# A change to a kernel

A Trainium2 kernel in raw Bass. Each change is traced through the code before it is run; then its result is given, and at the end why.

## The inputs

From the reference program:

~~~python
D_MODEL = 2048
BATCH = 1
SEQ = 256
DEPTH = 1
D_MIX = D_MODEL
HG_DK = 128
HG_DV = 128
HG_WIDTH = D_MIX // 2
HG_HEADS = HG_WIDTH // HG_DV
HG_QK = HG_HEADS * HG_DK
GDN_DK = 128
GDN_DV = 128
GDN_WIDTH = D_MIX - HG_WIDTH
GDN_HEADS = GDN_WIDTH // GDN_DV
GDN_QK = GDN_HEADS * GDN_DK
CONV_K = 4
CHUNK = 64
D_FF = 4 * D_MODEL
N_MOD = 6
EPS = 1e-6
HG_COLS = 2 * HG_QK + 2 * HG_WIDTH
GDN_CONV_CH = 2 * GDN_QK + GDN_WIDTH
GDN_COLS = GDN_CONV_CH + GDN_WIDTH + 2 * GDN_HEADS
IN_COLS = HG_COLS + GDN_COLS
D_CONV = D_MODEL // 2
CONV_WIDTH = 3
N_HEADS = 16
N_KV_HEADS = 4
HEAD_DIM = 64
D_ATTN = N_HEADS * HEAD_DIM
D_KV = N_KV_HEADS * HEAD_DIM
WINDOW = 128
BLOCK = 128
ROPE_THETA = 10000.0
N_BRANCH = 2
D_FF_2 = 5632
SPLIT_SIZES = (D_CONV, D_CONV, D_CONV, D_ATTN, D_KV, D_KV, D_MODEL, D_MODEL)
SPLIT_POINTS = tuple(int(p) for p in np.cumsum(SPLIT_SIZES)[:-1])
D_IN_PROJ = int(sum(SPLIT_SIZES))
_drawn_inputs = setup_inputs
def setup_inputs(seed=0):
    out = dict(first_inputs(seed))
    for name, value in second_inputs(seed + 1).items():
        if name != "x":
            out[name + "_2"] = value
    return out
def setup_inputs(seed=0):
    import zlib
    import numpy as np
    out = dict(_drawn_inputs(seed))
    spreads = {}
    factors = {'post_mix_norm': 2.689,
     'pre_ffn_norm': 2.752,
     'post_ffn_norm': 2.962,
     'hg_norm': 3.445,
     'gdn_norm': 4.327,
     'norm_mix_g_2': 3.163,
     'b_gate_2': 8.0,
     'sink_logits_2': 64.0,
     'norm_ffn_g_2': 15.54,
     'ffn_conv_b_2': 15.13,
     'norm_final_g_2': 7.946}
    for name, (base, spread) in spreads.items():
        noise = np.random.default_rng([zlib.crc32(name.encode()), seed]).standard_normal(out[name].shape)
        drawn = base * np.exp(spread * noise) if base else spread * noise
        out[name] = __import__('jax').numpy.asarray(drawn.astype(out[name].dtype))
    for name, factor in factors.items():
        out[name] = (out[name] * factor).astype(out[name].dtype)
    return out
~~~

## The kernel

This version passes the check below. Parts that the changes do not touch are left out, as marked.

~~~python
from contextlib import ExitStack
import numpy as np
import concourse.bass as bass
from concourse import mybir
F32 = mybir.dt.float32
F32R = mybir.dt.float32r
U32 = mybir.dt.uint32
ALU = mybir.AluOpType
ACT = mybir.ActivationFunctionType
AX = mybir.AxisListType
P = 128
SEQ = 256
NT = SEQ // P
D = 2048
KT = D // P
CH = 512
# ... lines 17 to 22 stand in the diff
UN = GH * NT
LEVELS = 7
EPS = 1e-6
LOWEST = -87.0
FF1 = 4 * D
FF2 = 5632
AH, AKV, AD = 16, 4, 64
# ... lines 30 to 69 left out
GEMM = {}
_g = 0
for _name, _n in SECTIONS:
    GEMM[_name] = _g
    _g += _n
STEPS = GEMM["ffn"]
# ... lines 76 to 82 stand in the diff
          (("gdn", 1, "v"), HG_COLS + 2048 + CH, 1), (("gdn", 1, "gate"), HG_COLS + 3072 + CH, 2),
# ... lines 84 to 86 left out
BUFFER = {_name: _b for _name, _c, _b in CHUNKS}
KEPT = {_x[0]: (_n % 2, _n // 2 + 1) for _n, _x in enumerate(CHUNKS)}
def ada_steps():
    early = [9, 9, 10, 11, 13, 14, 14, 15, 16, 19, 20, 20, 21, 22, 22, 23, 24, 24, 25, 26, 26]
    late = [29, 29, 30, 30, 31, 31, 32, 33, 34, 36, 36]
    second = FIRST + GDN_STAGES
# ... lines 93 to 99 stand in the diff
ADA_AT = {n: [k for k in range(len(ADA_STEP)) if ADA_STEP[k] == n] for n in range(STEPS)}
# ... lines 101 to 108 left out
SECOND = ([("in", _c, 8) for _name, _c in IN2] + [("za", 0, 8), ("zb", 0, 8), ("za", 1, 8), ("zb", 1, 8), ("oa", 0, 4), ("oo", 0, 4)]
          + [("za", 2, 8), ("zb", 2, 8), ("oa", 1, 4), ("oo", 1, 4), ("za", 3, 8), ("zb", 3, 8), ("oa", 2, 4), ("oo", 2, 4),
             ("oa", 3, 4), ("oo", 3, 4)] + [("mix", _n, 8) for _n in range(4)])
TWO_STEPS = sum(_n for _x, _c, _n in SECOND)
TWO_AT, TWO_END, CHUNK_AT = [], {}, {}
for _k, (_x, _c, _n) in enumerate(SECOND):
# ... lines 115 to 120 stand in the diff
TILE = {}
# ... lines 122 to 142 left out
USES = {}
_u = [0, 0, 0]
for _name, _n in [("win", (8, 8, 0)), ("out", (4, 4, 0)), ("ffn", (33, 32, 15)),
                  ("two", (15, 14, 0)), ("ffn2", (33, 22, 11))]:
    USES[_name] = list(_u)
    _u = [a + b for a, b in zip(_u, _n)]
def two_blocks(nc, ins, consts, out, probe=None):
    a = ins
    with ExitStack() as ctx:
        def sem(name):
            return ctx.enter_context(nc.semaphore(name))
# ... lines 154 to 156 left out
        def at(name, shape, kb, dt=F32):
            n = 4 * int(np.prod(shape))
            assert kb * KB + n <= 207 * KB, (name, kb, n)
            return nc.alloc_sbuf_tensor_at(name, [P] + list(shape), dt, offset=BASE + int(kb * KB))
# ... lines 161 to 164 left out
        op_a = [at("op_a_hi", [KT, SEQ], 48, F32R), at("op_a_lo", [KT, SEQ], 64, F32R)]
# ... lines 166 to 172 left out
        X = at("X", [NT, D], 125)
        acc = at("acc", [2, D], 141)
        ada_raw = at("ada_raw", [2, 2 * CH], 125)
        acc_w = at("acc_w", [D], 133)
        chunks = [at(f"chunk{n}", [NT, CH], 141 + 4 * n) for n in range(5)]
        ada_raw_f = at("ada_raw_f", [2, 2 * CH], 80)
        gate_rows_f = at("gate_rows_f", [2, D], 88)
        acc_f = at("acc_f", [D], 141)
        XN = at("XN", [NT, D], 157)
        H32 = at("H32", [2, 4, SEQ], 173)
# ... lines 183 to 188 stand in the diff
        Y = at("Y", [NT, D], 189)
# ... lines 190 to 199 left out
        proj2 = at("proj2", [NT, 9 * CH], 141)
        at_t = [at(f"at_t{n}", [UN, P], 177 + 4 * n) for n in range(7)]
        op_c = [at("op_c_hi", [KT, SEQ], 141, F32R), at("op_c_lo", [KT, SEQ], 157, F32R)]
        z_t = [[at(f"z{x}{n}", [NT, CH], 177 + 8 * n + 4 * k) for k, x in enumerate("ab")] for n in range(2)]
# ... lines 204 to 210 stand in the diff
        fin_norm = at("fin_norm", [D], 141)
# ... lines 212 to 215 left out
        def col(name):
            for r, tile in enumerate(ROW_TILES):
                k = 0
                for what, n in tile:
                    if what == name:
                        return cols[:, r, k:k + n]
                    k += n
            raise KeyError(name)
        used = [0]
        def tiny(n):
            used[0] += n
            assert used[0] <= 256
# ... lines 228 to 234 stand in the diff
        gsm = at("gsm", [256], 205)
# ... lines 236 to 247 left out
        def pair(n):
            return bank[:, 2 * n:2 * n + 2, :]
        def side(n):
            return (n + (n >= TILE[("op1", 0, "t0")]) + (n >= TILE[("op3", 0, "t0")])) % 2
        def half(n):
            return bank[:, 6:8, :] if side(n) == 0 else bank[:, 4:6, :]
        def flat(n):
            return half(n).rearrange("p b n -> p (b n)")
        loaded = sem("loaded")
        rows_zeroed = sem("rows_zeroed")
        x_landed = sem("x_landed")
# ... lines 259 to 267 stand in the diff
        w_used = sem("w_used")
        taken = [sem(f"pair{n}_taken") for n in range(3)]
# ... lines 270 to 273 left out
        dve_step = sem("dve_step")
# ... lines 275 to 280 left out
        norm_src = sem("norm_src")
        rms_raw = sem("rms_raw")
        xn_ready = sem("xn_ready")
# ... lines 284 to 289 stand in the diff
            "ge", "gate", "sq", "ss", "rs", "on", "o", "hi", "lo")}
# ... lines 291 to 295 left out
        ff = {n: sem("ff_" + n) for n in ("act", "made", "hi", "lo", "zero")}
        att = {n: sem("att_" + n) for n in ("cv", "conv", "m", "hi", "lo", "kr", "qr", "kt", "qt", "s", "mx", "p", "pt",
# ... lines 298 to 304 stand in the diff
                self.eng, self.s, self.n = eng, s, 0
            def link(self, ins):
                ins.then_inc(self.s, 1)
                self.n += 1
                self.eng.wait_ge(self.s, self.n)
            def mark(self, ins):
                ins.then_inc(self.s, 1)
                self.n += 1
# ... lines 313 to 319 stand in the diff
                pass
            else:
                act.wait_ge(w_used, g + gj - RAW + 1)
            nc.scalar.activation(w_hi[:, gj % RAW], raw[:, j % RAW], ACT.Copy).then_inc(hi_ready, 1)
        def split_lo(dve, g, gj, j):
            dve.wait_ge(hi_ready, g + gj + 1)
            nc.vector.tensor_tensor(w_lo[:, gj % RAW], raw[:, j % RAW], w_hi[:, gj % RAW].bitcast(F32),
                                    ALU.subtract).then_inc(lo_ready, 1)
# ... lines 328 to 345 left out
        def chunk(pe, g, gj, op, kts, where, kt0=0):
# ... lines 347 to 361 left out
        KP = KT // PK
# ... lines 363 to 370 left out
        def two_uses(k):
            return USES["two"][k % 2] + k // 2
# ... lines 373 to 375 left out
        o_out = out[0].rearrange("(t p) d -> p t d", p=P)
# ... lines 377 to 392 left out
        ADA_BASE = 4 * KT
# ... lines 394 to 404 left out
        def _(sp):
# ... lines 406 to 434 left out
            for n in range(STEPS):
# ... lines 436 to 443 left out
                if n == HG_FIRST + GROUPS * HG_STAGES + 2:
                    sp.wait_ge(hg["lo"], GROUPS)
                    sp.dma_start(gate_rows[:, 0], bcast(a["b_ada"][0, 2 * D:3 * D], D)).then_inc(late, 16)
                    sp.dma_start(gate_rows[:, 1], bcast(a["post_mix_norm"][0], D)).then_inc(late, 16)
# ... lines 448 to 454 stand in the diff
            for k in range(a0, a0 + 2):
# ... lines 456 to 501 left out
            sp.dma_start(fin_norm[:], bcast(a["norm_final_g_2"], D)).then_inc(late, 16)
# ... lines 503 to 512 stand in the diff
            def tile_free(n):
                if reader[side(n)] is not None:
                    pe.wait_ge(*reader[side(n)])
# ... lines 516 to 518 left out
            def units(n, fn, s, value, count=UN):
                tile_free(n)
                for u in range(count):
                    mm = fn(u, flat(n)[:, u * P:(u + 1) * P])
                tile_done(mm, n, s, value)
            def turned(o, src):
                return nc.tensor.transpose(o, src, ident)
# ... lines 526 to 541 left out
            pe.wait_ge(ada_used, 2 * KT)
# ... lines 543 to 559 stand in the diff
            QE, KE = [QE0, QE1], [KE0, KE1]
# ... lines 561 to 723 left out
            def gate_sums(name, q, src, ada, done):
                pe.wait_ge(ada_used, ada)
                for h in range(2):
                    n = TILE[(name, 0, q + str(h))]
                    tile_free(n)
                    for b in range(2):
                        mm = mul(half(n)[:, b], ones[:], src[:, (2 * h + b) * CH:(2 * h + b + 1) * CH])
                    tile_done(mm, n, gt_ready, done + h)
# ... lines 732 to 745 left out
            for n in range(STEPS):
# ... lines 747 to 753 left out
                else:
# ... lines 755 to 757 left out
                    if k == 0 and c % 4 == 0:
                        s = gd if c < 4 else hg
                        pe.wait_ge(s["hi"], GROUPS)
                        pe.wait_ge(s["lo"], GROUPS)
# ... lines 762 to 768 stand in the diff
# ... lines 769 to 774 left out
            def up_turning(g, where, turn):
                for j in range(KP):
# ... lines 777 to 785 stand in the diff
                        between()
                    pe.wait_ge(taken[x], u_ff[x] + 2 * i + c // 2 + (x == 0))
                    chunk(pe, g, gj + 2 * c, of(hid), 4, pair(x))
# ... lines 789 to 796 left out
            down(0, g0 + 8, KP, lambda: turn_hidden(1))
# ... lines 798 to 805 stand in the diff
# ... lines 806 to 870 left out
            for n in range(TWO_STEPS):
# ... lines 872 to 880 left out
                elif x == "mix":
                    op = of(op_c)
                    if c == 0:
                        pe.wait_ge(gate["lo"], j // 2 + 1)
                else:
                    op = of(op_a)
# ... lines 887 to 896 stand in the diff
# ... lines 897 to 939 left out
        def _(act):
            st = Steps(act, act_step)
            def take(n):
                act.wait_ge(made, n + 1)
            def f(dst, src, func, s=None, **kw):
                ins = nc.scalar.activation(dst, src, func, **kw)
                return ins if s is None else ins.then_inc(s, 1)
# ... lines 947 to 959 left out
            def rms(src, junk, *waits):
                for w in waits:
                    act.wait_ge(*w)
                for t in range(NT):
                    st.link(f(junk[:], src[:, t], ACT.Square, accum_out=sq_sum[:, t:t + 1]))
                st.link(f(r_a, sq_sum, ACT.Ln, scale=1.0 / D, bias=eps))
                f(rstd, r_a, ACT.Exp, rms_raw, scale=-0.5)
            def round_rows(k, g):
# ... lines 968 to 975 stand in the diff
            f(ab_hi[:], ab_raw[:], ACT.Copy, gd["ab_hi"])
# ... lines 977 to 1148 left out
            def keep(c):
# ... lines 1150 to 1152 left out
                f(chunks[CHUNKS[c][2]][:], pair(c % 2), ACT.Copy, taken[c % 2])
# ... lines 1154 to 1171 stand in the diff
                    split_hi(act, s, k, g, k)
                    if k in hooks:
                        hooks[k]()
# ... lines 1175 to 1182 left out
            def round_hidden(i, g):
                act.wait_ge(ff["made"], i + 1)
# ... lines 1185 to 1191 stand in the diff
                if first:
                    hooks[2] = lambda: relu_up(0, g0)
                hi_pieces(s0 - 8 + 16 * i, g, 16, hooks)
# ... lines 1195 to 1205 stand in the diff
                yield
# ... lines 1207 to 1242 left out
            def stages():
# ... lines 1244 to 1248 left out
                yield from conv_stages()
# ... lines 1250 to 1256 stand in the diff
                act.wait_ge(taken[k % 2], two_uses(k) + 1)
                f(z[:], z[:], ACT.Sigmoid, gate["e"])
# ... lines 1259 to 1269 stand in the diff
                    keep_in(k)
                k = TWO_END.get(n - 2)
                if k is not None and SECOND[k][0] in ("za", "zb"):
                    gate_sigmoid(k)
# ... lines 1274 to 1289 stand in the diff
                    act.wait_ge(f2["lo"], i)
                f(sga[:], cva[:], ACT.Silu, f2["e"])
            def round_hidden2(i, g, op=hid2):
                act.wait_ge(f2["h"], i + 1)
# ... lines 1294 to 1300 stand in the diff
                         19: lambda: take_up(i, 1, g + 16), 20: lambda: silu_up(i)}
# ... lines 1302 to 1309 left out
                ffn2_turn(i)
# ... lines 1311 to 1317 stand in the diff
            st = Steps(dve, dve_step)
            def take(n):
                dve.wait_ge(made, n + 1)
# ... lines 1321 to 1324 left out
            def tt(out_, x, y, op, s=None):
                ins = v.tensor_tensor(out_, x, y, op)
                return ins if s is None else ins.then_inc(s, 1)
# ... lines 1328 to 1346 left out
            def add_ada(kt, src, dst, first=False):
                if first:
                    v.tensor_scalar(dst, src, kt, None, ALU.mult).then_inc(ada_used, 1)
                else:
# ... lines 1351 to 1376 stand in the diff
                    n = TILE[(name, 0, f"t{q}")]
                    take(n)
                    if q >= 2:
                        dve.wait_ge(op_lo, 4 * k + q - 1)
# ... lines 1381 to 1396 stand in the diff
                kt, q = n % KT, n // KT
# ... lines 1398 to 1653 left out
            def gate_row(name, q, dst, rows_, landed_late):
                dve.wait_ge(late, landed_late)
                for h in range(2):
                    n = TILE[(name, 0, q + str(h))]
                    take(n)
                    part = slice(1024 * h, 1024 * (h + 1))
# ... lines 1660 to 1665 stand in the diff
# ... lines 1666 to 1669 left out
                for g in range(GROUPS):
# ... lines 1671 to 1677 stand in the diff
                dve.wait_ge(taken[c % 2], USES["out"][c % 2] + c // 2)
# ... lines 1679 to 1709 stand in the diff
                tt(dst[:, :, CH * c:CH * (c + 1)], dst[:, :, CH * c:CH * (c + 1)], pair(x), ALU.add, taken[x])
            def low_hidden(i):
                dve.wait_ge(ff["hi"], i + 1)
                tt(hid[1][:].rearrange("p k n -> p (k n)"), flat(0), hid[0][:].rearrange("p k n -> p (k n)").bitcast(F32),
                   ALU.subtract, ff["lo"])
            s0, g0 = GEMM["ffn"], GEMM["ffn"]
            lows(g0, KP, {}, 2)
# ... lines 1717 to 1723 stand in the diff
# ... lines 1724 to 1738 left out
# ... lines 1739 to 1751 stand in the diff
                k = CHUNK_AT[("in", c)]
                dve.wait_ge(taken[k % 2], two_uses(k) + 1)
# ... lines 1754 to 1856 left out
                    tt(part[1], tile(M), part[0].bitcast(F32), ALU.subtract, att["lo"])
# ... lines 1858 to 1865 left out
            def gate_in(k, x, n):
                y = int(x == "zb")
# ... lines 1868 to 1875 stand in the diff
                            .index(("zb" if y else "za", n)))
                dve.wait_ge(gate["made"], n)
# ... lines 1878 to 1898 left out
# ... lines 1899 to 1912 stand in the diff
# ... lines 1913 to 1921 left out
                for j in range(4):
                    ins = v.scalar_tensor_tensor(out=dst[:, j, 1:], in0=src[:, j, :SEQ - 1], scalar=at_(taps_f[0], j),
# ... lines 1924 to 1926 left out
                for j in range(4):
                    ins = v.scalar_tensor_tensor(out=dst[:, j, :SEQ - 1], in0=src[:, j, 1:], scalar=at_(taps_f[2], j),
# ... lines 1929 to 1938 left out
            def ffn2_turn(i, first=False):
# ... lines 1940 to 1948 left out
                else:
# ... lines 1950 to 1969 stand in the diff
# ... lines 1970 to 2018 left out
    arrays, ins = {}, {}
# ... lines 2020 to 2022 left out
        ins[name] = nc.dram_tensor(f"in_{name}", x.shape, mybir.dt.from_np(x.dtype), kind="ExternalInput").ap()
# ... lines 2024 to 2029 left out
~~~

## The check

Each version is built for the chip and then run in the instruction-level simulator with its race detector on. The run must end, and the outputs must be finite and agree with the reference within bounds. A version can fail by a data race, a semaphore race, a deadlock, NaN or inf, wrong values, a read of memory that it has not written, or a refusal by the build. The simulator fills memory that was never written with NaN and refuses most reads of bytes that still belong to an earlier tile.

## Change 1, to the kernel above

~~~diff
--- before.py
+++ after.py
@@ -17,6 +17,7 @@
 PK = 2
 RAW = 4
 EARLY = 8
+EARLY_USES = 4
 HEADS = 8
 GH = 4
 GROUPS = HEADS // GH
@@ -76,7 +77,7 @@
 FIRST = 27
 GDN_STAGES, HG_STAGES = 37, 19
 HG_FIRST = FIRST + GROUPS * GDN_STAGES
-GT_STEP = STEPS - 2
+GT_STEP = STEPS - 11
 CHUNKS = [(("gdn", 0, "q"), HG_COLS, 0), (("gdn", 0, "k"), HG_COLS + 1024, 1), (("gdn", 0, "v"), HG_COLS + 2048, 2),
           (("gdn", 0, "gate"), HG_COLS + 3072, 3),
           (("gdn", 1, "q"), HG_COLS + CH, 4), (("gdn", 1, "k"), HG_COLS + 1024 + CH, 0),
@@ -93,7 +94,7 @@
     shift = [2 * n + 2 for n in range(11)] + [FIRST + k for k in early]
     scale = [FIRST + k for k in late] + [second + k for k in early]
     gate = ([second + k for k in late] + [HG_FIRST + HG_STAGES * g + k for g in range(GROUPS) for k in (0, 0, 11, 14, 15, 16, 18)]
-            + [HG_FIRST + GROUPS * HG_STAGES + k for k in (1, 3, 5, 8, 11, 13, 15)])
+            + [HG_FIRST + GROUPS * HG_STAGES + k for k in (0, 1, 3, 4, 6, 7, 8)])
     assert len(shift) == len(scale) == len(gate) == 2 * KT
     return shift + scale + gate
 ADA_STEP = ada_steps()
@@ -115,6 +116,7 @@
     TWO_AT += [(_k, _j) for _j in range(_n)]
     TWO_END[len(TWO_AT) - 1] = _k
     CHUNK_AT[(_x, _c)] = _k
+SECOND_LAST = len(SECOND) - 1
 ATT_STEP = 25
 CONV_STEP = 74
 TURN_STEP = {_n + 4: SECOND[_k][1] for _n, _k in TWO_END.items() if SECOND[_k][0] == "oo"}
@@ -183,6 +185,9 @@
         X_T = at("X_T", [KT, SEQ], 173)
         junk = at("junk", [D], 64)
         junk_y = at("junk_y", [D], 149)
+        junk_2 = at("junk_2", [CH], 177)
+        junk_3 = at("junk_3", [CH], 185)
+        XO = at("XO", [NT, D], 189)
         Y1 = at("Y1", [NT, D], 48)
         X0 = at("X0", [NT, D], 64)
         gate_rows = at("gate_rows", [2, D], 173)
@@ -204,7 +209,7 @@
         ma = at("ma", [2, NT, CH], 197)
         gbias = [at(f"gbias{n}", [2, CH], 193 - 20 * n) for n in range(2)]
         hid2 = [at("hid2_hi", [4, SEQ], 157, F32R), at("hid2_lo", [4, SEQ], 161, F32R)]
-        hid2_end = [at("hid2_end_hi", [4, SEQ], 185, F32R), at("hid2_end_lo", [4, SEQ], 189, F32R)]
+        hid2_end = [at("hid2_end_hi", [4, SEQ], 149, F32R), at("hid2_end_lo", [4, SEQ], 153, F32R)]
         up_a, up_g = at("up_a", [NT, CH], 165), at("up_g", [NT, CH], 169)
         cva, cvg = at("cva", [4, SEQ], 173), at("cvg", [4, SEQ], 177)
         sga = at("sga", [4, SEQ], 181)
@@ -228,7 +233,8 @@
             return small[:, used[0] - n:used[0]]
         c_act, scale_m, shift_m, scale_f, shift_f = (tiny(KT) for _ in range(5))
         lb, one_lb, tmp16 = tiny(HEADS), tiny(HEADS), tiny(KT)
-        sq_sum, rstd, r_a, r_ms, r_b, r_n = (tiny(NT) for _ in range(6))
+        sq_sum, rstd, r_a, r_ms, r_b, r_n, r_two, r_three = (tiny(NT) for _ in range(8))
+        parts = tiny(4 * NT).rearrange("p (t c) -> p t c", t=NT)
         eps = tiny(1)
         hsum, hrstd = tiny(UN), tiny(UN)
         k_mx, k_nm, k_sum, k_es, k_rd = (tiny(8) for _ in range(5))
@@ -259,9 +265,9 @@
         late = sem("late")
         ab_landed = sem("ab_landed")
         landed = [sem(f"landed{n}") for n in range(RAW)]
-        early_landed = [sem(f"early_landed{n}") for n in range(EARLY)]
+        ada_landed = [sem(f"ada_landed{n}") for n in range(2)]
+        early_landed = landed[:2] + ada_landed + [sem(f"early_landed{n}") for n in range(4, EARLY)]
         xt_ready = sem("xt_ready")
-        ada_landed = [sem(f"ada_landed{n}") for n in range(2)]
         ada_used = sem("ada_used")
         hi_ready = sem("hi_ready")
         lo_ready = sem("lo_ready")
@@ -284,6 +290,9 @@
         h32_ready = sem("h32_ready")
         op_hi = sem("op_hi")
         op_lo = sem("op_lo")
+        sq_part = sem("sq_part")
+        sq_ready = sem("sq_ready")
+        r_ready = sem("r_ready")
         stored = sem("stored")
         hg = {n: sem("hg_" + n) for n in (
             "zero", "q", "e", "f", "lf", "d", "exp", "qe", "ke", "pred", "kd", "kde", "qde", "kh", "qd", "kht", "s1",
@@ -298,7 +307,7 @@
                                             "es", "pv")}
         gate = {n: sem("gate_" + n) for n in ("e", "m", "made", "hi", "lo")}
         f2 = {n: sem("f2_" + n) for n in ("made", "cva", "cvg", "e", "h", "hi", "lo", "sum")}
-        fin = {n: sem("fin_" + n) for n in ("out",)}
+        fin = {n: sem("fin_" + n) for n in ("out", "rest")}
         block = ctx.enter_context(nc.Block())
         class Steps:
             def __init__(self, eng, s):
@@ -313,7 +322,7 @@
             def wait(self):
                 self.eng.wait_ge(self.s, self.n)
         def raw_landed(eng, s, j):
-            eng.wait_ge(landed[j % RAW], 4 * (s + j - j % RAW) + 16)
+            eng.wait_ge(landed[j % RAW], (16 * EARLY_USES if j % RAW < 2 else 0) + 4 * (s + j - j % RAW) + 16)
         def split_hi(act, s, j, g, gj):
             raw_landed(act, s, j)
             if isinstance(g, int) and g + gj < RAW:
@@ -448,7 +457,7 @@
             s, g = GEMM["ffn"], GEMM["ffn"]
             for k in range(KP):
                 load_w("ffn", s, g, k, w_piece(w_ff1, PK * k, 0))
-            sp.wait_ge(norm_src, 1)
+            sp.wait_ge(norm_src, NT)
             sp.dma_start(gate_rows_f[:, 0], bcast(a["b_ada"][0, 5 * D:6 * D], D)).then_inc(late, 16)
             sp.dma_start(gate_rows_f[:, 1], bcast(a["post_ffn_norm"][0], D)).then_inc(late, 16)
             a0 = 3 * 2 * KT
@@ -503,10 +512,12 @@
             for c in range(4):
                 for k in range(2):
                     load_w("ffn2", s + 256, g + 256, 2 * c + k, w_piece(w_dn, FF2 // P - 4 + PK * k, CH * c))
-            for t in range(NT):
-                sp.wait_ge(fin["out"], t + 1)
-                sp.dma_start(o_out[:, t], XN[:, t]).then_inc(stored, 16)
-            sp.wait_ge(stored, 16 * NT)
+            for h in range(2):
+                for t, s in ((0, fin["out"]), (1, fin["rest"])):
+                    part = slice(D // 2 * h, D // 2 * (h + 1))
+                    sp.wait_ge(s, h + 1)
+                    sp.dma_start(o_out[:, t, part], XO[:, t, part]).then_inc(stored, 16)
+            sp.wait_ge(stored, 16 * 2 * NT)
         @block.tensor
         def _(pe):
             reader = [None, None]
@@ -543,17 +554,22 @@
             column_sums(TILE[("mod", 0, "sh")], acc[:, 0], 1)
             pe.wait_ge(ada_used, 4 * KT)
             column_sums(TILE[("mod", 0, "sc")], acc[:, 1], 2)
-            def turn_rows(name, k):
-                pe.wait_ge(xn_ready, 2 * k + 2)
-                for q in range(4):
-                    n = TILE[(name, 0, f"t{q}")]
-                    units(n, lambda u, o: turned(o, XN[:, u % NT, (4 * q + u // NT) * P:(4 * q + u // NT + 1) * P]),
-                          h32_ready, 4 * k + q + 1)
+            def turn_normed(q):
+                pe.wait_ge(xn_ready, 3 + q)
+                n = TILE[("op1", 0, f"t{q}")]
+                units(n, lambda u, o: turned(o, XN[:, u % NT, (4 * q + u // NT) * P:(4 * q + u // NT + 1) * P]),
+                      h32_ready, 4 + q + 1)
+            def turn_rows(k, q):
+                n = TILE[(f"op{k}", 0, f"t{q}")]
+                units(n, lambda u, o: turned(o, X[:, u % NT, (4 * q + u // NT) * P:(4 * q + u // NT + 1) * P]),
+                      op_lo, 4 * k + q + 1)
             def first_chunk(g, where, k):
-                if k != 2:
-                    assert side(TILE[(f"op{k}", 0, "t2")]) == 1
-                    pe.wait_ge(h32_ready, 4 * k + 3)
+                assert side(TILE[(f"op{k}", 0, "t2")]) == 1
+                pe.wait_ge(*((h32_ready, 7) if k == 1 else (op_lo, 15)))
                 for j in range(KP):
+                    if k == 3 and j == 2:
+                        pe.wait_ge(taken[SECOND_LAST % 2], two_uses(SECOND_LAST) + 1)
+                        turn_rows(3, 3)
                     pe.wait_ge(op_lo, 4 * k + j // 2 + 1)
                     piece(pe, g, j, *of(op_a), PK * j, where, j == 0, j == KP - 1)
             Q, K, B, D0, D1, QE0, QE1, KE0, KE1, A = hg_t
@@ -762,7 +778,8 @@
                     piece(pe, 0, n, *of_b(8 if c < 4 else 0), PK * k, pair(c % 2), k == 0, k == 3)
                 next(stage, None)
             next(stage, None)
-            turn_rows("op1", 1)
+            for q in range(4):
+                turn_normed(q)
             u_ff = USES["ffn"]
             def turn_block(src, s):
                 for kt in range(4):
@@ -777,9 +794,11 @@
                     piece(pe, g, j, *of(op_a), PK * j, where, j == 0, j == KP - 1)
                     if j == 3:
                         turn()
-            def down(i, g, gj, between=None):
+            def down(i, g, gj, between=None, begin=None):
                 pe.wait_ge(ff["hi"], i + 1)
                 pe.wait_ge(ff["lo"], i + 1)
+                if begin:
+                    begin()
                 for c in range(4):
                     x = (c + 1) % 2
                     if c == 2 and between:
@@ -798,8 +817,10 @@
             with pe.Fori(2, FF1 // CH) as i:
                 up(i, g0 - 8 + 16 * i)
                 down(i - 1, g0 - 8 + 16 * i, KP, lambda: turn_hidden(i))
-            down(FF1 // CH - 1, g0 + 248, 0, lambda: gate_sums("gt2", "f", acc_f, ADA_BASE + 8 * KT, 3))
-            turn_rows("op2", 2)
+            down(FF1 // CH - 1, g0 + 248, 0, begin=lambda: gate_sums("gt2", "f", acc_f, ADA_BASE + 8 * KT, 3))
+            for q in range(2):
+                pe.wait_ge(norm_src, NT + q + 1)
+                turn_rows(2, q)
             S, KR, PT, QTs, KTs = at_t[0:2], at_t[2], at_t[2:4], at_t[4:6], at_t[6]
             def attention_stages():
                 yield
@@ -887,10 +908,16 @@
                     if k == 0:
                         pe.wait_ge(op_lo, 8 + j // 2 + 1)
                 piece(pe, GEMM["two"], n, *op, PK * j, pair(k % 2), j == 0, j == pieces - 1)
+                if n in (1, 3):
+                    pe.wait_ge(norm_src, NT + 3 + n // 2)
+                    turn_rows(2, 2 + n // 2)
+                if TWO_END.get(n - 2, 0) and SECOND[TWO_END[n - 2]][0] == "mix":
+                    c = SECOND[TWO_END[n - 2]][1]
+                    pe.wait_ge(taken[TWO_END[n - 2] % 2], two_uses(TWO_END[n - 2]) + 1)
+                    turn_rows(3, c)
                 if n in TURN_STEP:
                     turn_mixed(TURN_STEP[n])
                 next(stage, None)
-            turn_rows("op3", 3)
             u_f2 = USES["ffn2"]
             def up2(i, g, turn=None):
                 pe.wait_ge(taken[2], u_f2[2] + i)
@@ -968,8 +995,27 @@
                 for q in range(4):
                     act.wait_ge(h32_ready, 4 * k + q + 1)
                     f(op_a[0][:, 4 * q:4 * q + 4], X_T[:, 4 * q:4 * q + 4] if k == 0 else H32[:, q % 2], ACT.Copy, op_hi)
-                    if k or q < 3:
+                    if k == 0 and q < 3:
                         split_hi(act, g, q, g, q)
+            squared = [0]
+            def squares(src, c, into):
+                part = slice(CH * c, CH * (c + 1))
+                if squared[0]:
+                    act.wait_ge(sq_part, squared[0])
+                st.link(f(into[:, 0:CH], src[:, 0, part], ACT.Square, accum_out=parts[:, 0, c:c + 1]))
+                f(into[:, 0:CH], src[:, 1, part], ACT.Square, sq_part, accum_out=parts[:, 1, c:c + 1])
+                squared[0] += 1
+            def root(n):
+                act.wait_ge(sq_ready, n)
+                st.link(f(r_a, sq_sum, ACT.Ln, scale=1.0 / D, bias=eps))
+                f(rstd, r_a, ACT.Exp, rms_raw, scale=-0.5)
+            def scaled_hi(k, q, gain):
+                n = TILE[(f"op{k}", 0, f"t{q}")]
+                take(n)
+                for kt in range(4):
+                    x = 4 * q + kt
+                    ins = f(op_a[0][:, x], flat(n)[:, kt * SEQ:(kt + 1) * SEQ], ACT.Copy, scale=gain[:, x:x + 1])
+                ins.then_inc(op_hi, 1)
             act.wait_ge(ones_set, 1)
             rms(X, junk, (x_landed, 16))
             act.wait_ge(ab_landed, 16)
@@ -1154,18 +1200,28 @@
             def keep_out(c):
                 act.wait_ge(w_used, GEMM["out"] + 4 * (c + 1))
                 f(Y1[:, :, CH * c:CH * (c + 1)], pair(c % 2), ACT.Copy, taken[c % 2])
+            def squares_out(c):
+                act.wait_ge(hg["lo"], GROUPS)
+                act.wait_ge(taken[c % 2], USES["out"][c % 2] + 3 + c // 2)
+                squares(Y1, c, junk_y)
             stage = stages()
             for n in range(STEPS):
-                if n + 3 < STEPS:
-                    split_hi(act, 0, n + 3, 0, n + 3)
+                split_hi(act, 0, n + 3, 0, n + 3)
                 if n % KP == 1 and KP < n <= GEMM["out"] + KP:
                     keep(n // KP - 1)
                 if n >= GEMM["out"] and (n - GEMM["out"] - 5) % 4 == 0 and 0 <= (n - GEMM["out"] - 5) // 4 < 4:
                     keep_out((n - GEMM["out"] - 5) // 4)
                 next(stage, None)
+                if n in (STEPS - 10, STEPS - 6, STEPS - 2):
+                    squares_out((n - STEPS + 10) // 4)
             u = USES["ffn"]
-            rms(Y1, junk_y, (taken[0], u[0]), (taken[1], u[1]))
-            rms(X, junk, (norm_src, 1))
+            squares_out(3)
+            root(1)
+            for t in range(NT):
+                act.wait_ge(norm_src, t + 1)
+                st.link(f(junk_y[:], X[:, t], ACT.Square, accum_out=sq_sum[:, t:t + 1]))
+            st.link(f(r_a, sq_sum, ACT.Ln, scale=1.0 / D, bias=eps))
+            f(rstd, r_a, ACT.Exp, rms_raw, scale=-0.5)
             round_rows(1, GEMM["ffn"])
             def hi_pieces(s, g, n, hooks, first=0):
                 for k in range(first, n):
@@ -1185,7 +1241,7 @@
                 act.wait_ge(w_used, g)
                 f(hid[0][:].rearrange("p k n -> p (k n)"), flat(0), ACT.Copy, ff["hi"])
             s0, g0 = GEMM["ffn"], GEMM["ffn"]
-            hi_pieces(s0, g0, KP, {}, RAW)
+            hi_pieces(s0, g0, KP, {}, RAW - 1)
             def ffn_turn(i, first=False):
                 g = g0 - 8 + 16 * i
                 hooks = {5: lambda: round_hidden(i - 1, g), 11: lambda: relu_up(i, g)}
@@ -1195,11 +1251,21 @@
             ffn_turn(1, True)
             with act.Fori(2, FF1 // CH) as i:
                 ffn_turn(i)
-            hi_pieces(s0 + 248, g0 + 248, 8, {2: lambda: round_hidden(FF1 // CH - 1, g0 + 248)})
             u = USES["two"]
-            rms(Y, junk, (taken[0], u[0]), (taken[1], u[1]))
-            rms(X, junk, (norm_src, 2))
-            round_rows(2, GEMM["two"])
+            def squares_down(c):
+                act.wait_ge(taken[(c + 1) % 2], u[(c + 1) % 2] - 1 + c // 2)
+                squares(Y, c, junk_y)
+            hi_pieces(s0 + 248, g0 + 248, 11, {2: lambda: round_hidden(FF1 // CH - 1, g0 + 248),
+                                               8: lambda: squares_down(0), 10: lambda: squares_down(1)})
+            squares_down(2)
+            squares_down(3)
+            root(2)
+            for q in range(4):
+                scaled_hi(2, q, col("mix2"))
+                squares(X, q, junk_y)
+                if q == 1:
+                    split_hi(act, GEMM["two"], RAW - 1, GEMM["two"], RAW - 1)
+            root(3)
             S, PT, QTs, KTs = at_t[0:2], at_t[2:4], at_t[4:6], at_t[6]
             def attention_stages():
                 yield
@@ -1250,7 +1316,10 @@
             def keep_in(k):
                 c = SECOND[k][1]
                 act.wait_ge(taken[k % 2], two_uses(k))
-                f(proj2[:, :, CH * c:CH * (c + 1)], pair(k % 2), ACT.Copy, taken[k % 2])
+                act.wait_ge(r_ready, 1)
+                for t in range(NT):
+                    ins = f(proj2[:, t, CH * c:CH * (c + 1)], pair(k % 2)[:, t], ACT.Copy, scale=r_two[:, t:t + 1])
+                ins.then_inc(taken[k % 2], 1)
             def gate_sigmoid(k):
                 x, n = SECOND[k][:2]
                 z = z_t[n % 2][x == "zb"]
@@ -1259,11 +1328,20 @@
             def round_mixed(n):
                 act.wait_ge(gate["made"], n + 1)
                 f(op_c[0][:, 4 * n:4 * n + 4].rearrange("p k n -> p (k n)"), flat(0), ACT.Copy, gate["hi"])
+            def squares_mix(k):
+                act.wait_ge(taken[k % 2], two_uses(k) + 1)
+                squares(X, SECOND[k][1], junk_2)
             stage = stages()
             g = GEMM["two"]
             for n in range(TWO_STEPS):
-                if n >= 1 and n + 3 < TWO_STEPS:
+                if n >= 1:
                     split_hi(act, g, n + 3, g, n + 3)
+                k = TWO_END.get(n - 2)
+                if k is not None and SECOND[k][0] == "mix":
+                    squares_mix(k)
+                k = TWO_END.get(n - 3)
+                if k is not None and SECOND[k][0] == "mix":
+                    scaled_hi(3, SECOND[k][1], col("ffn2"))
                 k = TWO_END.get(n - 1)
                 if k is not None and SECOND[k][0] == "in":
                     act.wait_ge(w_used, g + n)
@@ -1274,16 +1352,20 @@
                 if n in TURN_STEP:
                     round_mixed(TURN_STEP[n])
                 next(stage, None)
-            u = USES["ffn2"]
+            squares_mix(SECOND_LAST)
+            scaled_hi(3, 3, col("ffn2"))
             exp_ln_tables()
-            rms(X, junk, (taken[0], u[0]), (taken[1], u[1]))
-            round_rows(3, GEMM["ffn2"])
+            root(4)
             s0, g0 = GEMM["ffn2"], GEMM["ffn2"]
             def take_up(i, k, g):
                 act.wait_ge(w_used, g)
                 if not (isinstance(i, int) and i == 0):
                     act.wait_ge(f2["made"], 2 * i - 1 + k)
-                f((up_a, up_g)[k][:], pair((2, 0)[k]), ACT.Copy, taken[(2, 0)[k]])
+                if isinstance(i, int) and i == 0 and k == 0:
+                    act.wait_ge(r_ready, 2)
+                for t in range(NT):
+                    ins = f((up_a, up_g)[k][:, t], pair((2, 0)[k])[:, t], ACT.Copy, scale=r_three[:, t:t + 1])
+                ins.then_inc(taken[(2, 0)[k]], 1)
             def silu_up(i):
                 act.wait_ge(f2["cva"], i + 1)
                 if not (isinstance(i, int) and i == 0):
@@ -1294,7 +1376,7 @@
                 if g is not None:
                     act.wait_ge(w_used, g)
                 f(op[0][:], sga[:], ACT.Copy, f2["hi"])
-            hi_pieces(s0, g0, 16, {11: lambda: take_up(0, 0, g0 + 8)}, RAW)
+            hi_pieces(s0, g0, 16, {11: lambda: take_up(0, 0, g0 + 8)}, RAW - 1)
             def ffn2_turn(i, first=False):
                 g = g0 - 8 + 24 * i
                 hooks = {5: lambda: round_hidden2(i - 1, g), 11: lambda: take_up(i, 0, g + 8),
@@ -1311,7 +1393,14 @@
             n = FF2 // CH - 1
             hi_pieces(s0 + 256, g0 + 256, 8, {1: lambda: round_hidden2(n, None, hid2_end)})
             exp_ln_tables()
-            rms(X, junk, (taken[0], _u[0]), (taken[1], _u[1]))
+            for c in range(4):
+                act.wait_ge(taken[(c + 1) % 2], _u[(c + 1) % 2] - 1 + c // 2)
+                squares(X, c, junk_3)
+            root(5)
+            act.wait_ge(r_ready, 3)
+            for h in range(2):
+                part = XO[:, 1, D // 2 * h:D // 2 * (h + 1)]
+                f(part, part, ACT.Copy, fin["rest"], scale=r_n[:, 1:2])
         @block.vector
         def _(dve):
             v = nc.vector
@@ -1351,26 +1440,49 @@
                     v.scalar_tensor_tensor(out=dst, in0=src, scalar=kt, in1=dst, op0=ALU.mult, op1=ALU.add).then_inc(ada_used, 1)
             def add_woven_ada(k):
                 kt, h = k % (2 * KT) // 2, k % 2
-                dve.wait_ge(ada_landed[h], 16 * (k // 2) + 16)
+                dve.wait_ge(ada_landed[h], 16 * EARLY_USES + 16 * (k // 2) + 16)
                 if kt:
                     dve.wait_ge(ada_used, ADA_BASE + k - 1)
                 add_ada(c_act[:, kt:kt + 1], ada_raw[:, h], acc_w[:, 2 * CH * h:2 * CH * (h + 1)], kt == 0)
-            def newton(k):
+            def newton(k, r=None, done=None):
+                if not k:
+                    dve.wait_ge(rms_raw, 1)
+                st.link(v.tensor_scalar(r_ms, sq_sum, 1.0 / D, EPS, ALU.mult, ALU.add))
                 dve.wait_ge(rms_raw, k + 1)
-                st.link(v.tensor_scalar(r_ms, sq_sum, 1.0 / D, EPS, ALU.mult, ALU.add))
                 st.link(tt(r_b, rstd, rstd, ALU.mult))
                 st.link(tt(r_b, r_b, r_ms, ALU.mult))
                 st.link(v.tensor_scalar(r_b, r_b, -0.5, 1.5, ALU.mult, ALU.add))
-                st.link(tt(r_n, rstd, r_b, ALU.mult))
+                if done:
+                    tt(r, rstd, r_b, ALU.mult, r_ready)
+                    dve.wait_ge(r_ready, done)
+                else:
+                    st.link(tt(r_n, rstd, r_b, ALU.mult))
+            def gather(n):
+                dve.wait_ge(sq_part, 4 * n)
+                v.tensor_reduce(sq_sum, parts, AX.X, ALU.add).then_inc(sq_ready, 1)
+                dve.wait_ge(sq_ready, n)
             def scaled_rows():
                 for t in range(NT):
                     v.tensor_scalar(XN[:, t], X[:, t], r_n[:, t:t + 1], None, ALU.mult).then_inc(xn_ready, 1)
+            def scaled_lo(k, q, gain):
+                n = TILE[(f"op{k}", 0, f"t{q}")]
+                dve.wait_ge(op_hi, 4 * k + q + 1)
+                for kt in range(4):
+                    x = 4 * q + kt
+                    ins = v.scalar_tensor_tensor(out=op_a[1][:, x], in0=flat(n)[:, kt * SEQ:(kt + 1) * SEQ], scalar=gain[:, x:x + 1],
+                                                 in1=op_a[0][:, x].bitcast(F32), op0=ALU.mult, op1=ALU.subtract)
+                ins.then_inc(op_lo, 1)
             def low_rows(k, q, src):
                 dve.wait_ge(op_hi, 4 * k + q + 1)
                 tt(op_a[1][:, 4 * q:4 * q + 4], src, op_a[0][:, 4 * q:4 * q + 4].bitcast(F32), ALU.subtract, op_lo)
-            def operand(name, k, r, scale, shift, g):
+            def operand(name, k, r, scale, shift):
+                dve.wait_ge(rms_raw, r + 1)
                 newton(r)
-                scaled_rows()
+                for q in range(4):
+                    for t in range(NT):
+                        part = slice(CH * q, CH * (q + 1))
+                        ins = v.tensor_scalar(XN[:, t, part], X[:, t, part], r_n[:, t:t + 1], None, ALU.mult)
+                    ins.then_inc(xn_ready, 1)
                 def low(q):
                     low_rows(k, q, H32[:, q % 2])
                 for q in range(4):
@@ -1381,16 +1493,11 @@
                     for kt in range(4):
                         x = 4 * q + kt
                         src = flat(n)[:, kt * SEQ:(kt + 1) * SEQ]
-                        if shift is None:
-                            ins = v.tensor_scalar(H32[:, q % 2, kt], src, scale[:, x:x + 1], None, ALU.mult)
-                        else:
-                            ins = v.tensor_scalar(H32[:, q % 2, kt], src, scale[:, x:x + 1], shift[:, x:x + 1],
-                                                  ALU.mult, ALU.add)
+                        ins = v.tensor_scalar(H32[:, q % 2, kt], src, scale[:, x:x + 1], shift[:, x:x + 1],
+                                              ALU.mult, ALU.add)
                     ins.then_inc(h32_ready, 1)
                     if q:
                         low(q - 1)
-                    if q >= 2:
-                        split_lo(dve, g, q - 2, q - 2)
                 low(3)
             dve.wait_ge(acc_zeroed, 1)
             for n in range(2 * KT):
@@ -1660,6 +1767,10 @@
                     tt(dst[:, part], flat(n), rows_[:, 0, part], ALU.add, gt_ready)
                     dve.wait_ge(gt_ready, (1 if q == "m" else 3) + h)
                     st.link(tt(dst[:, part], dst[:, part], rows_[:, 1, part], ALU.mult))
+                    yield
+            def times_gate(src, c, gate_):
+                d = src[:, :, CH * c:CH * (c + 1)]
+                st.mark(tt(d, d, gate_[:, CH * c:CH * (c + 1)].unsqueeze(1).to_broadcast([P, NT, CH]), ALU.mult))
             def stages():
                 yield
                 yield from decay_stages()
@@ -1671,7 +1782,7 @@
                     yield from hg_stages(g)
                 for _ in range(GT_STEP - HG_FIRST - GROUPS * HG_STAGES):
                     yield
-                gate_row("gt", "m", acc_w, gate_rows, 32)
+                yield from gate_row("gt", "m", acc_w, gate_rows, 32)
             def add_out(c):
                 dve.wait_ge(w_used, GEMM["out"] + 4 * (c + 1))
                 d = Y1[:, :, CH * (c % 4):CH * (c % 4 + 1)]
@@ -1679,31 +1790,31 @@
                 tt(d, d, pair(c % 2), ALU.add, taken[c % 2])
             stage = stages()
             for n in range(STEPS):
-                if n + 2 < STEPS:
-                    split_lo(dve, 0, n + 2, n + 2)
+                split_lo(dve, 0, n + 2, n + 2)
                 for k in ADA_AT[n]:
                     add_woven_ada(k)
                 c = n - GEMM["out"] - 5
                 if c >= 16 and c % 4 == 0:
                     add_out(c // 4)
                 next(stage, None)
-            next(stage, None)
+                if n in (STEPS - 9, STEPS - 5, STEPS - 1):
+                    c = (n - STEPS + 9) // 4
+                    dve.wait_ge(sq_part, c + 1)
+                    times_gate(Y1, c, acc_w)
             add_out(7)
+            gather(1)
+            times_gate(Y1, 3, acc_w)
+            newton(1)
+            dve.wait_ge(x_landed, 32)
+            for t in range(NT):
+                v.scalar_tensor_tensor(out=X[:, t], in0=Y1[:, t], scalar=r_n[:, t:t + 1], in1=X0[:, t],
+                                       op0=ALU.mult, op1=ALU.add).then_inc(norm_src, 1)
+            operand("op1", 1, 2, scale_f, shift_f)
             def lows(g, n, hooks, first=0):
                 for k in range(first, n):
                     split_lo(dve, g, k, k)
                     if k in hooks:
                         hooks[k]()
-            def residual(r, y, gate, x, x_from):
-                newton(r)
-                for t in range(NT):
-                    st.link(v.scalar_tensor_tensor(out=y[:, t], in0=y[:, t], scalar=r_n[:, t:t + 1], in1=gate[:],
-                                                   op0=ALU.mult, op1=ALU.mult))
-                st.link(tt(x[:], x_from[:], y[:], ALU.add))
-                v.tensor_copy(r_b, r_n).then_inc(norm_src, 1)
-            dve.wait_ge(x_landed, 32)
-            residual(1, Y1, acc_w, X, X0)
-            operand("op1", 1, 2, scale_f, shift_f, GEMM["ffn"])
             def add_down(dst, i, c, g):
                 x = (c + 1) % 2
                 dve.wait_ge(w_used, g)
@@ -1717,7 +1828,7 @@
             dve.wait_ge(ff["zero"], 1)
             def add_ffn_ada(kt, h, first=False):
                 a0 = 6 * KT
-                dve.wait_ge(ada_landed[h], 16 * (a0 // 2 + kt) + 16)
+                dve.wait_ge(ada_landed[h], 16 * EARLY_USES + 16 * (a0 // 2 + kt) + 16)
                 if not first:
                     dve.wait_ge(ada_used, ADA_BASE + a0 + 2 * kt + h - 1)
                 add_ada(c_act[:, kt:kt + 1] if isinstance(kt, int) else c_act[:, bass.ds(kt, 1)], ada_raw_f[:, h],
@@ -1739,13 +1850,38 @@
             with dve.Fori(2, FF1 // CH) as i:
                 ffn_turn(i)
             i, g = FF1 // CH - 1, g0 + 248
-            lows(g, 8, {1: lambda: add_down(Y, i, 2, g - 2), 2: lambda: (add_down(Y, i, 3, g), low_hidden(i)),
-                        5: lambda: add_down(Y, i, 0, g + 2),
-                        7: lambda: (add_down(Y, i, 1, g + 4), gate_row("gt2", "f", acc_f, gate_rows_f, 64))})
+            gt2 = gate_row("gt2", "f", acc_f, gate_rows_f, 64)
+            def times_down(c):
+                dve.wait_ge(sq_part, 4 + c + 1)
+                times_gate(Y, c, acc_f)
+            lows(g, 10, {1: lambda: add_down(Y, i, 2, g - 2), 2: lambda: (add_down(Y, i, 3, g), low_hidden(i)),
+                         3: lambda: next(gt2), 4: lambda: next(gt2),
+                         5: lambda: add_down(Y, i, 0, g + 2), 7: lambda: add_down(Y, i, 1, g + 4)})
+            times_down(0)
             add_down(Y, i, 2, g + 6)
+            times_down(1)
             add_down(Y, i, 3, g + 8)
-            residual(3, Y, acc_f, X, X)
-            operand("op2", 2, 4, col("mix2"), None, GEMM["two"])
+            times_down(2)
+            gather(2)
+            times_down(3)
+            newton(3)
+            def residual_quarter(q):
+                part = slice(CH * q, CH * (q + 1))
+                for t in range(NT):
+                    ins = v.scalar_tensor_tensor(out=X[:, t, part], in0=Y[:, t, part], scalar=r_n[:, t:t + 1], in1=X[:, t, part],
+                                                 op0=ALU.mult, op1=ALU.add)
+                ins.then_inc(norm_src, 1)
+            residual_quarter(0)
+            residual_quarter(1)
+            for q in range(4):
+                scaled_lo(2, q, col("mix2"))
+                if q < 2:
+                    residual_quarter(2 + q)
+                if q == 1:
+                    for j in (2, 3):
+                        split_lo(dve, GEMM["two"], j, j)
+            gather(3)
+            newton(4, r_two, 1)
             C, M = at_t[5], at_t[6]
             S, KR, TMP = at_t[0:2], at_t[2], at_t[3]
             def kept(c):
@@ -1868,8 +2004,10 @@
                 dve.wait_ge(late, 64 + 32 * (n + 1))
                 if n >= 2:
                     dve.wait_ge(gate["m"], n - 1)
-                b = gbias[n % 2][:, y].unsqueeze(1)
-                tt(z_t[n % 2][y][:], pair(k % 2), b.to_broadcast([P, NT, CH]), ALU.add, taken[k % 2])
+                for t in range(NT):
+                    ins = v.scalar_tensor_tensor(out=z_t[n % 2][y][:, t], in0=pair(k % 2)[:, t], scalar=r_two[:, t:t + 1],
+                                                 in1=gbias[n % 2][:, y], op0=ALU.mult, op1=ALU.add)
+                ins.then_inc(taken[k % 2], 1)
             def branch(k, x, n):
                 y = int(x == "oo")
                 dve.wait_ge(gate["e"], 1 + [SECOND[j][:2] for j in range(len(SECOND)) if SECOND[j][0] in ("za", "zb")]
@@ -1899,14 +2037,19 @@
             stage = stages()
             g = GEMM["two"]
             for n in range(TWO_STEPS):
-                if n + 2 < TWO_STEPS:
+                if n >= 2:
                     split_lo(dve, g, n + 2, n + 2)
                 chunk_done(n - 1)
+                k = TWO_END.get(n - 4)
+                if k is not None and SECOND[k][0] == "mix":
+                    scaled_lo(3, SECOND[k][1], col("ffn2"))
                 if n in TURN_STEP:
                     low_mixed(TURN_STEP[n])
                 next(stage, None)
             chunk_done(TWO_STEPS - 1)
-            operand("op3", 3, 5, col("ffn2"), None, GEMM["ffn2"])
+            scaled_lo(3, 3, col("ffn2"))
+            gather(4)
+            newton(5, r_three, 2)
             g0 = GEMM["ffn2"]
             taps_f, bias_f = [cols[:, 2 + k, 0:88] for k in range(3)], col("ffn_bias")
             def conv_up(i, k, dst, s):
@@ -1950,20 +2093,28 @@
                     hooks[1] = lambda: add_down(X, i, 2, g - 2)
                     hooks[3] = lambda: add_down(X, i, 3, g)
                 lows(g, 24, hooks)
+            def times_final(c):
+                part = slice(CH * c, CH * (c + 1))
+                st.mark(tt(XO[:, :, part], X[:, :, part], fin_norm[:, part].unsqueeze(1).to_broadcast([P, NT, CH]), ALU.mult))
             ffn2_turn(1, True)
             with dve.Fori(2, FF2 // CH) as i:
                 ffn2_turn(i)
             i, g = FF2 // CH - 1, g0 + 256
             lows(g, 8, {0: lambda: product_up(i), 1: lambda: (low_hidden2(i, hid2_end), add_down(X, i, 2, g - 2)),
                         2: lambda: add_down(X, i, 3, g),
-                        5: lambda: add_down(X, i, 0, g + 2), 7: lambda: add_down(X, i, 1, g + 4)})
+                        5: lambda: add_down(X, i, 0, g + 2), 6: lambda: (dve.wait_ge(late, 16 * 13), times_final(0)),
+                        7: lambda: add_down(X, i, 1, g + 4)})
+            times_final(1)
             add_down(X, i, 2, g + 6)
+            times_final(2)
             add_down(X, i, 3, g + 8)
-            newton(6)
-            dve.wait_ge(late, 16 * 13)
-            for t in range(NT):
-                v.scalar_tensor_tensor(out=XN[:, t], in0=X[:, t], scalar=r_n[:, t:t + 1], in1=fin_norm[:],
-                                       op0=ALU.mult, op1=ALU.mult).then_inc(fin["out"], 1)
+            gather(5)
+            times_final(3)
+            newton(6, r_n, 3)
+            st.wait()
+            for h in range(2):
+                part = XO[:, 0, D // 2 * h:D // 2 * (h + 1)]
+                v.tensor_scalar(part, part, r_n[:, 0:1], None, ALU.mult).then_inc(fin["out"], 1)
         @block.gpsimd
         def _(pool):
             p = nc.gpsimd
~~~

### Trace

**1. Inventory of the diff, in order.**
- `EARLY_USES = 4`. `GT_STEP` moves to `STEPS - 11`, and the last seven gate ada steps move earlier. `SECOND_LAST` is added.
- New tiles: `junk_2` 177, `junk_3` 185, `XO` 189–205. `hid2_end` moves to 149–157.
- New small columns: `r_two`, `r_three`, `parts`.
- `early_landed` reuses `landed[:2]` and `ada_landed`. New semaphores: `sq_part`, `sq_ready`, `r_ready`, `fin["rest"]`.
- `raw_landed` (for `j % RAW < 2`) and the ada waits gain 64.
- SP: `norm_src` wait becomes NT; the output is stored in four pieces from `XO`.
- PE: `turn_normed`, `turn_rows(k, q)` reading `X`, new `first_chunk` waits, `begin` in `down`, turns woven into the second GEMM.
- ACT: `squares`, `root`, `scaled_hi`; `keep_in` and `take_up` scale by `r_two`/`r_three`.
- DVE: `newton`, `gather`, `scaled_lo`, quartered `operand`, `times_gate`, `times_down`, `residual_quarter`, scaled `gate_in`, `times_final`, new tail.

**2. Schedule numbers.** "win" has 16 chunks of 8 pieces and "out" 8 of 4, so `STEPS` = 160 and `GEMM["out"]` = 128. HG stages end at 139, the last ada step is 147, and `GT_STEP` = 149. The gate rows are requested at 141. `gate_row` yields after h=0 (149) and h=1 (150), and the first `times_gate` is at 151. The gate is ready in time.

**3. Shared landing semaphores.** With 32 early pieces over 8 semaphores, each gets 4 uses, or 64 counts, matching `16 * EARLY_USES`. Could the first weight DMA help satisfy the early wait for 64? The SP lines that order those issues are left out; nothing printed decides it.

**4. Piece coverage.** At the first handover ACT's `n + 3` reaches 162 and `hi_pieces(..., RAW - 1)` starts at 163. DVE's `n + 2` reaches 161 and `lows(..., 2)` starts at 162. At the second, ACT covers 0–2 through 11 pieces, 3 inside the quarter loop, then 4 from n=1. DVE covers 0–1, then 2–3, then 4 from n=2. No gap or duplicate.

**5. `squares_out`.** `USES["out"]` is 8 for both pairs. Waits for c=0,1,2,3 are 11,11,12,12, the counts after `add_out(4..7)`. ACT runs at 150, 154, 158; DVE multiplies at 151, 155, 159 after `sq_part` 1, 2, 3. Is `junk_y` (149–157) still chunk data? `act.wait_ge(hg["lo"], GROUPS)` puts it after the heads' final operand work.

**6. First residual.** `X[:, 1]` covers 133–141, the bytes of `acc_w`. The marked `times_gate(Y1, 3, acc_w)` shares `st`, so the next `st.link` in `newton(1)` waits for it too. ACT's `norm_src` waits 1 and 2 order its reads of `X`. `xn_ready` is 2 before `operand`, so `3 + q` is right, and each tile's reader is `h32_ready` 5..8.

**7. `sq_part`, `parts`, `rstd`.** Four increments per group give 4, 8, 12, 16, 20, matching `gather(1..5)`. Could ACT overwrite `parts` before the reduce reads it? Each `root(n)` waits `sq_ready >= n` first. `rms_raw` runs 1 to 7, matching `newton(0..6)`. A new `rstd` waits for a gather issued behind the previous, fully linked newton.

**8. Last FFN block.** `USES["two"]` is (45, 44, 15). `squares_down` waits 43, 44, 44, 45 on pairs 1, 0, 1, 0, which are the last adds. Can `begin` deadlock? It follows the hidden operand's hi and lo waits, both gate tiles take opposite halves, and DVE reads them at pieces 3 and 4, whose split needs nothing past piece 0, which PE reaches without waiting for those reads. PE chunk 3 waits 44 on pair 0, given by the add at hook 7. No cycle. `times_down(c)` waits `sq_part` before reading `Y`, so here ACT's square closes the DVE read-after-write.

**9. Op2 weaving.** `norm_src` targets are 3, 4, then 5 at n=1 and 6 at n=3. PE n=4 needs `op_lo` 11, made from the tile turned at n=1. Tiles two apart share a half and wait on `op_lo`. DVE splits pieces 2 and 3 after q=1, and ACT splits 3 at q=1. It advances. `scaled_lo` has one PSUM tensor input and one in SBUF, which the PSUM rule permits.

**10. Op3 weaving.** Mix chunks end at 175, 183, 191, 199. PE turns at 177, 185, 193, and the last inside `first_chunk` at j=2. `two_uses(28) + 1` is the fifteenth use of pair 0. `op_lo` 15 frees banks 4–5 before the first ffn2 chunk writes there. `r_ready` 1, 2, 3 match the three newton calls and their readers. The hidden SP waits cannot be examined.

**11. Final tail on DVE.** `times_final(c)` is `st.mark(tt(XO[:, :, part], X[:, :, part], ...))`, reading `X`. Those columns are written by `add_down`, whose last line is `tt(dst[...], dst[...], pair(x), ALU.add, taken[x])`. It increments `taken[x]` and DVE does not wait on it. What stands between writer and reader?
- c=1: hook 7 is `add_down(X, i, 1, g + 4)`. It is the last act of `lows`, and `times_final(1)` is the next DVE instruction. No wait lies between them. Its `w_used` wait precedes the write.
- c=2: `add_down(X, i, 2, g + 6)` is followed directly by `times_final(2)`. Again nothing.
- c=0: the add is hook 5 and the product hook 6. Between are `split_lo` 6, whose `hi_ready` depends on `w_used` g+3 (pieces g to g+2), and a wait on `late`. Neither follows the add's completion.
- c=3: `gather(5)` waits `sq_part` 20, behind ACT's `taken` waits. Closed.

**12. Does queue order close it?** The Trainium skill's VectorE page says the DRAIN does not make a same-engine read-after-write safe: a following op can see the tail of the previous output stale unless a semaphore or another op intervenes. For c=1 and c=2 neither is there. `Steps.link` waits on its own completion for such pairs, and step 8's products had a cross-engine wait instead. ACT's later `taken` waits order ACT only, and `st.wait()` before the row scaling covers `XO`, too late for the read of `X`.

**13. Remaining places.** `XO` ends at 205 KiB, where `gsm` begins, and `hid2_end` at 149–157 sits between `fin_norm` and `hid2`. Stores total 4 × 16 = 64, matching the wait. ACT scales row 1 after `r_ready` 3, behind links that include every product mark.

**14. Weighing.** Counts and handovers up to the tail close on the printed lines. The unordered DVE reads of `X` in `times_final(0)`, `(1)` and `(2)` occur on every schedule, adjacently for the latter two. The forecast is a data race on `X` in SBUF between `add_down` and `times_final`.

Verdict before the run: it fails with a data race (chance of passing: 8 in 100).

### Result

The version failed with a data race.

~~~text
RaceCondition: Single-core race (core 0)
READ(X_64) without proper synchronization with prior op WRITE(X_64) which is DVE instruction #2080, but this READ is only synchronized with DVE instructions through #2076.
Prior Instruction I-15602 : DVE TensorTensor wait:S[w_used]>=874 out=[dt.float32@X_64_set:[[4096, 128], [2048, 2], [1, 512]]] in=[dt.float32@X_64_set:[[4096, 128], [2048, 2], [1, 512]], dt.float32@bank_set+1024:[[4096, 128], [1, 1024]]] op=AluOpType.add  update:S[pair1_taken]++1
Current Instruction I-15606 : DVE TensorTensor wait:S[late]>=208 out=[dt.float32@XO_83_set:[[4096, 128], [2048, 2], [1, 512]]] in=[dt.float32@X_64_set:[[4096, 128], [2048, 2], [1, 512]], dt.float32@fin_norm_146_set:[[2048, 128], [0, 2], [1, 512]]] op=AluOpType.mult  update:S[dve_step]++1
~~~

## Trying a fix

Step 11 found this fault, and step 12 why queue order is no cure. I-15602 is the hook 5 `add_down` for c=0 (`w_used` 874 is 616 + 256 + 2); I-15606 is `times_final(0)` behind `late` 208. `times_final` must wait on `taken`; placed there, one wait also mends c=1 and c=2.

~~~diff
--- before.py
+++ after.py
@@ -2095,4 +2095,5 @@
                 lows(g, 24, hooks)
             def times_final(c):
+                dve.wait_ge(taken[(c + 1) % 2], _u[(c + 1) % 2] - 1 + c // 2)
                 part = slice(CH * c, CH * (c + 1))
                 st.mark(tt(XO[:, :, part], X[:, :, part], fin_norm[:, part].unsqueeze(1).to_broadcast([P, NT, CH]), ALU.mult))
~~~

The totals in `_u` are 93 for pair 0 and 80 for pair 1, so c=0 to 3 wait for 79, 92, 80 and 93, each reached by its own `add_down`. Every counted increment precedes the wait in DVE order and the next one on that pair follows it, so neither deadlock nor semaphore race is expected. The remaining risk is a hidden fault in the later tail or in the bytes under `XO`, some of whose users are left out. Chance of passing: 83 in 100.

The patched version passed the check.

The run confirms that the wait in `times_final` closes the reported read and that no other fault hid behind it in the simulator; the patched version was not run on a chip. The fault is cured and the change kept, though c=3 needed no wait, as `gather(5)` already ordered it. "Every counted increment precedes the wait in DVE order" is false: ACT raised some, in `take_up` for one. For c=2 and c=3 no next increment follows.

## Why change 1 failed

The checker's rule is that a VectorE read of what VectorE wrote needs a wait that covers the write, or an explicit drain. Before the change ACT's `rms(X, ...)` waited for the last `taken` counts, and DVE's `newton(6)` waited on `rms_raw` behind it before reading `X`.

Chip (not run): the Trainium skill's VectorE page says that one intervening DVE op removes the stale read. `split_lo` 6 intervenes for c=0, so there the message is stricter than that measurement. No op shields c=1 and c=2. The page's stale tail was seen by a bf16 copy of only the tail just written; this fp32 product starts at the first columns the add wrote, so whether it would read stale data on a chip is left open here.

The trace in hindsight. The verdict before the run was right. Step 11 decided it, for c=0, the reported pair, and for c=1 and c=2; step 12 supplied the chip rule. Step 7 is false in "A new `rstd` waits for a gather issued behind the previous": the third `rstd` follows `act.wait_ge(norm_src, t + 1)` with no gather, and `norm_src` comes after `newton(1)`, so it is still safe. Steps 3 and 10 left doubts over SP lines that are left out; the patched version's pass settles them for the simulator only. The trace named no separate second fault.

To carry over. When a fused operation is split so that a VectorE product reads columns just written by a VectorE add, check that VectorE itself waits for the completion of the add or of a later VectorE compute instruction (the message counts what is synchronized as "through #2076"), or on a semaphore that another engine raises after waiting for the add, as `sq_part` does, or runs an explicit drain between them; another engine's wait alone, or an unrelated wait between them, does not order the read for the checker.
